# A change to a kernel

A Trainium2 kernel in Tile for eight cores. Each change is traced through the code before it is run; then its result is given, and at the end why.

## The inputs

From the reference program:

~~~python
D_MODEL = 1024
BATCH = 1
SEQ = 1024
DEPTH = 1
D_MIX = D_MODEL
CONV_GROUPS = 4
CONV_WIDTH = D_MIX // 4
CONV_K = 3
SB_HEADS = 6
SB_HEAD_DIM = 64
SB_WIDTH = SB_HEADS * SB_HEAD_DIM
SB_BLOCK = 128
GLA_HEADS = 4
GLA_WIDTH = D_MIX - CONV_WIDTH - SB_WIDTH
GLA_DV = GLA_WIDTH // GLA_HEADS
GLA_DK = GLA_DV // 2
GLA_KEY_WIDTH = GLA_HEADS * GLA_DK
GLA_GATE_RANK = 16
GLA_GATE_NORM = 16.0
GLA_CHUNK = 64
PROJ_SIZES = (CONV_WIDTH, CONV_WIDTH, CONV_WIDTH,
              SB_WIDTH, SB_WIDTH, SB_WIDTH,
              GLA_KEY_WIDTH, GLA_KEY_WIDTH, GLA_WIDTH, GLA_WIDTH, GLA_GATE_RANK)
D_PROJ = 3 * CONV_WIDTH + 3 * SB_WIDTH + 2 * GLA_KEY_WIDTH + 2 * GLA_WIDTH + GLA_GATE_RANK
N_EXPERTS = 16
N_GROUPS = 4
EXPERTS_PER_GROUP = N_EXPERTS // N_GROUPS
TOP_K = 2
D_EXPERT = 512
ALPHA = (2 * DEPTH) ** 0.25
BETA = (8 * DEPTH) ** -0.25
LN_EPS = 1e-5
RMS_EPS = 1e-6
kernel_name = "hybrid_conv_sb_gla_grouped_moe_deepnorm"
_drawn_inputs = setup_float32
def setup_float32(seed: int = 0) -> dict:
    key = jax.random.key(0)
    ks = jax.random.split(key, 20)
    f32 = jnp.float32
    nrm = lambda k, shape, s: jax.random.normal(k, shape, f32) * s
    x = nrm(ks[0], (BATCH, SEQ, D_MODEL), 1.0)
    w_in = nrm(ks[1], (DEPTH, D_MODEL, D_PROJ), D_MODEL ** -0.5)
    conv_w = nrm(ks[2], (DEPTH, CONV_K, CONV_WIDTH), CONV_K ** -0.5)
    conv_b = nrm(ks[3], (DEPTH, CONV_WIDTH), 0.01)
    gla_w_gate2 = nrm(ks[4], (DEPTH, GLA_GATE_RANK, GLA_KEY_WIDTH), GLA_GATE_RANK ** -0.5)
    gla_b_gate = nrm(ks[5], (DEPTH, GLA_KEY_WIDTH), 0.01)
    gla_norm_w = 1.0 + nrm(ks[6], (DEPTH, GLA_DV), 0.01)
    w_out = nrm(ks[7], (DEPTH, D_MIX, D_MODEL), D_MIX ** -0.5 * BETA)
    ln1_g = 1.0 + nrm(ks[8], (DEPTH, D_MODEL), 0.01)
    ln1_b = nrm(ks[9], (DEPTH, D_MODEL), 0.01)
    router_w = nrm(ks[10], (D_MODEL, N_EXPERTS), D_MODEL ** -0.5)
    router_bias = nrm(ks[11], (N_EXPERTS,), 0.01)
    w1 = nrm(ks[12], (DEPTH, N_EXPERTS, D_MODEL, D_EXPERT), D_MODEL ** -0.5)
    w3 = nrm(ks[13], (DEPTH, N_EXPERTS, D_MODEL, D_EXPERT), D_MODEL ** -0.5)
    w2 = nrm(ks[14], (DEPTH, N_EXPERTS, D_EXPERT, D_MODEL), D_EXPERT ** -0.5 * BETA)
    ln2_g = 1.0 + nrm(ks[15], (DEPTH, D_MODEL), 0.01)
    ln2_b = nrm(ks[16], (DEPTH, D_MODEL), 0.01)
    return {"x": x, "w_in": w_in, "conv_w": conv_w, "conv_b": conv_b,
            "gla_w_gate2": gla_w_gate2, "gla_b_gate": gla_b_gate, "gla_norm_w": gla_norm_w,
            "w_out": w_out, "ln1_g": ln1_g, "ln1_b": ln1_b,
            "router_w": router_w, "router_bias": router_bias,
            "w1": w1, "w3": w3, "w2": w2, "ln2_g": ln2_g, "ln2_b": ln2_b}
def setup_float32(seed=0):
    import zlib
    import numpy as np
    out = dict(_drawn_inputs(seed))
    spreads = {}
    factors = {'conv_b': 6.544, 'gla_b_gate': 7.431, 'gla_norm_w': 5.377, 'ln2_g': 5.728, 'ln2_b': 5.715}
    for name, (base, spread) in spreads.items():
        noise = np.random.default_rng([zlib.crc32(name.encode()), seed]).standard_normal(out[name].shape)
        drawn = base * np.exp(spread * noise) if base else spread * noise
        out[name] = __import__('jax').numpy.asarray(drawn.astype(out[name].dtype))
    for name, factor in factors.items():
        out[name] = (out[name] * factor).astype(out[name].dtype)
    return out
def setup_inputs():
    return {k: jnp.asarray(v).astype(jnp.bfloat16) for k, v in setup_float32(0).items()}
~~~

## The kernel

This version passes the check below. Parts that the changes do not touch are left out, as marked.

~~~python
import math
import numpy as np
import ml_dtypes
import concourse.bass as bass
from concourse import mybir
bf = mybir.dt.bfloat16
f32 = mybir.dt.float32
u32 = mybir.dt.uint32
ALU = mybir.AluOpType
ACT = mybir.ActivationFunctionType
AX = mybir.AxisListType
RG = [list(range(8))]
ALPHA = 2 ** 0.25
CAP = 160
TAIL = CAP - 128
def input_shard_spec():
    return {}
def _const_table():
    p = np.arange(128)[:, None]
    f = np.arange(128)[None, :]
    cols = {}
    parts = []
    def add(name, a):
        cols[name] = (sum(x.shape[1] for x in parts), a.shape[1])
        parts.append(a.astype(np.float32))
    add("lneg", -(p >= f).astype(np.float32))
    add("oneneg", -np.ones((128, 128)))
    add("ltri", (p < f))
    add("ones", np.ones((128, 128)))
    add("mgla", ((p <= f) & (p // 64 == f // 64)))
    add("slots", np.broadcast_to(np.arange(256)[None], (128, 256)))
    idx = np.zeros((128, 8, 3))
    idx[:, :, 0] = np.arange(128)[:, None]
    idx[:, :, 1] = 128 * np.arange(8)[None]
    idx[:, :, 2] = 1
    add("idx", idx.reshape(128, 24))
    tie = (np.arange(4)[None, :] < np.arange(4)[:, None]).astype(np.float32)
    add("tie", np.broadcast_to(np.tile(tie.reshape(1, 16), (1, 4)), (128, 64)))
    tbl = np.concatenate(parts, 1)
    return tbl.astype(ml_dtypes.bfloat16), cols
def _diag_table():
    p = np.arange(128)[:, None, None]
    r = np.arange(8)[None, :, None]
    i = np.arange(16)[None, None, :]
    return (p < 8 * i + r).astype(np.float32).astype(ml_dtypes.bfloat16)
def kernel(tc, ins, outs):
    nc = tc.nc
    V, S, P, T, SY = nc.vector, nc.scalar, nc.gpsimd, nc.tensor, nc.sync
    x = ins["x"][0]
    w_in = ins["w_in"][0].rearrange("(k p) c -> p k c", p=128)
    out = outs[0][0]
    pid = nc.partition_id()
    ctab, ccol = _const_table()
    c_dram = nc.inline_tensor(ctab, name="ctab")
    i_dram = nc.inline_tensor(np.eye(128, dtype=np.float32).astype(ml_dtypes.bfloat16), name="itab")
    d_dram = nc.inline_tensor(_diag_table(), name="dtab")
    from contextlib import ExitStack
    es = ExitStack()
    sb = es.enter_context(tc.sbuf_pool(name="sb", bufs=1))
    ps = es.enter_context(tc.psum_pool(name="ps", bufs=1))
    dr = es.enter_context(tc.tile_pool(name="dr", bufs=1, space=bass.MemoryType.DRAM))
    def t(shape, dt, name, **k):
        return sb.tile(shape, dt, name=name, tag=k.pop("tag", name), **k)
    def pt(name, shape=(128, 512), dt=f32, tag="ps", bufs=7):
        return ps.tile(list(shape), dt, name=name, tag=tag, bufs=bufs)
    ET = mybir.EngineType
    ms_ = es.enter_context(tc.manual_schedule(engines={ET.PE, ET.Activation, ET.DVE, ET.SP}))
    S.preload_act_table_set("softplus")
    ct = t([128, ctab.shape[1]], bf, "ct")
    idt = t([128, 128], bf, "idt")
    xs = t([128, 8, 1024], bf, "xs", tag="big0")
    xv = x.rearrange("(b p) d -> p b d", p=128)
    SY.dma_start(out=idt[:], in_=i_dram[:, :])
    SY.dma_start(out=xs[:, 0:1, :], in_=xv[:, 0:1, :])
    SY.dma_start(out=xs[:, 1:2, :], in_=xv[:, 1:2, :])
    SY.dma_start(out=xs[:, 2:4, :], in_=xv[:, 2:4, :])
    ident = idt[:]
    def C(name):
        o, n = ccol[name]
        return ct[:, o:o + n]
    h = pid // 2
    odd = pid % 2
    oth = pid + 1 - 2 * odd
    wA = t([128, 8, 96], bf, "wA")
    wB = t([128, 8, 112], bf, "wB")
    wC = t([128, 8, 112], bf, "wC")
    wV = t([128, 8, 192], bf, "wV")
    P.memset(wC[:, :, 48:64], 0.0)
    def wl(eng, dst, start, n):
        eng.dma_start(out=dst, in_=w_in[:, :, bass.ds(start, n)])
    for j in range(3):
        wl(SY, wB[:, :, 16 * j:16 * j + 16], 1152 + 128 * j + 16 * pid, 16)
        wl(SY, wB[:, :, 48 + 16 * j:64 + 16 * j], 768 + 128 * j + 16 * pid, 16)
    SY.dma_start(out=wB[:, :, 96:112], in_=w_in[:, :, 3072:3088])
    SY.dma_start(out=xs[:, 4:6, :], in_=xv[:, 4:6, :])
    SY.dma_start(out=xs[:, 6:8, :], in_=xv[:, 6:8, :])
    wl(SY, wV[:, :, 0:48], 1536 + 48 * pid, 48)
    wl(SY, wV[:, :, 48:96], 2304 + 48 * pid, 48)
    wl(SY, wV[:, :, 96:144], 2304 + 48 * oth, 48)
    wl(SY, wV[:, :, 144:192], 2688 + 48 * pid, 48)
    wg2 = t([128, 48], bf, "wg2")
    SY.dma_start(out=wg2[96:112, :], in_=ins["gla_w_gate2"][0][:, bass.ds(48 * h, 48)])
    prm = t([64, 8], f32, "prm")
    prb = t([64, 8], bf, "prb")
    P.memset(prb[:], 0.0)
    SY.dma_start(out=prb[0:48, 0:1], in_=ins["gla_b_gate"][0:1, bass.ds(48 * h, 48)].rearrange("o p -> p o"))
    SY.dma_start(out=prb[0:32, 2:5], in_=ins["conv_w"][0][:, bass.ds(32 * pid, 32)].rearrange("j p -> p j"),
                 allow_slow_non_contiguous=True)
    SY.dma_start(out=prb[0:32, 5:6], in_=ins["conv_b"][0:1, bass.ds(32 * pid, 32)].rearrange("o p -> p o"))
    P.tensor_copy(out=prm[:], in_=prb[:])
    P.tensor_scalar_mul(out=prm[:, 0:1], in0=prm[:, 0:1], scalar1=-1.0)
    dw = t([32, 3, 32], bf, "dw")
    for j in range(3):
        P.tensor_scalar_mul(out=dw[:, j, :], in0=ident[0:32, 0:32], scalar1=prm[0:32, 2 + j:3 + j])
    eps6 = t([128, 2], f32, "eps6")
    P.memset(eps6[:, 0:1], 1e-6)
    P.memset(eps6[:, 1:2], 1e-5)
    dmask = t([128, 1, 16], bf, "dmask")
    SY.dma_start(out=dmask[:], in_=d_dram[:, bass.ds(pid, 1), :])
    wl(SY, wC[:, :, 0:48], 1920 + 48 * h, 48)
    wl(SY, wC[:, :, 64:112], 2112 + 48 * h, 48)
    SY.dma_start(out=ct[:], in_=c_dram[:, :])
    for j in range(3):
        wl(SY, wA[:, :, 32 * j:32 * j + 32], 256 * j + 32 * pid, 32)
    nwb = t([128, 48], bf, "nwb")
    SY.dma_start(out=nwb[:], in_=ins["gla_norm_w"][0:1, bass.ds(48 * odd, 48)].to_broadcast((128, 48)))
    nw = t([128, 48], f32, "nw")
    P.tensor_copy(out=nw[:], in_=nwb[:])
    gate_t = t([1, 64], bf, "gate_t")
    def after(ap, j):
        SY.dma_start(out=gate_t[:, 8 * j:8 * j + 8], in_=ap)
    wz = t([128, 512], bf, "wz")
    V.memset(wz[:], 0.0)
    wps_ = pt("warm")
    for j in range(7):
        T.matmul(wps_[:], lhsT=wz[:, 0:128], rhs=wz[:], start=True, stop=True)
    xT = t([128, 8, 1024], bf, "xT", tag="big1")
    kT = t([112, 1024], bf, "kT")
    qT = t([96, 8, 128], bf, "qT")
    def proj_half(wt, m, name, hf):
        pp = pt(f"{name}{hf}")
        for k in range(8):
            T.matmul(pp[0:m, :], lhsT=wt[:, k, 0:m], rhs=xT[:, k, 512 * hf:512 * hf + 512],
                     start=(k == 0), stop=(k == 7))
        return pp
    def tr(b):
        pp = pt(f"xtp{b}", (128, 8, 128), bf)
        for k in range(8):
            T.transpose(pp[:, k, :], xs[:, b, 128 * k:128 * k + 128], ident)
        if b % 2:
            V.tensor_copy(out=xT[:, :, 128 * b:128 * b + 128], in_=pp[:])
        else:
            S.copy(out=xT[:, :, 128 * b:128 * b + 128], in_=pp[:])
    def kq_out(pp, hf):
        sl = slice(512 * hf, 512 * hf + 512)
        S.copy(out=kT[:, sl], in_=pp[0:112, :])
        V.tensor_scalar_mul(out=qT[:, :, 64 * hf:64 * hf + 64], in0=pp[0:96, :].rearrange("p (i r) -> p r i", r=8), scalar1=0.125)
    for b in range(4):
# ... lines 159 to 166 left out
    kq_out(pk1, 1)
    kA = t([128, 3, 1024], bf, "kA", tag="big0")
    qA = t([128, 3, 128], bf, "qA")
    vA = t([128, 8, 8, 48], bf, "vA")
# ... lines 171 to 173 left out
    th = t([128, 8, 48], f32, "th")
    spg = t([48, 1024], f32, "spg", tag="f3")
    rst = t([48, 16, 64], bf, "rst")
    P.memset(rst[:], 1.0)
    P.memset(rst[:, :, 0:1], 0.0)
    bc = t([48, 1024], f32, "bc", tag="f4")
    def values_proj(b):
        pp = pt(f"pV{b}", (128, 2, 192))
        for bb in range(2):
            for k in range(8):
                T.matmul(pp[:, bb, :], lhsT=xT[:, k, 128 * (b + bb):128 * (b + bb) + 128], rhs=wV[:, k, :],
                         start=(bb == 0 and k == 0), stop=(k == 7), skip_group_check=True)
        return pp
    for hf in range(2):
        pp = pt(f"pg{hf}")
        T.matmul(pp[0:48, :], lhsT=wg2[96:112, :], rhs=kT[96:112, 512 * hf:512 * hf + 512], start=True, stop=True)
        S.activation(out=spg[:, 512 * hf:512 * hf + 512], in_=pp[0:48, :], func=ACT.Softplus, scale=-1.0, bias=prm[0:48, 0:1])
    V.tensor_tensor_scan(out=bc[:], data0=rst[:].rearrange("p c j -> p (c j)"), data1=spg[:], initial=0.0, op0=ALU.mult, op1=ALU.add)
    for b in range(0, 8, 2):
        pp = values_proj(b)
        if b in (2, 4):
            S.copy(out=vall[:, b:b + 2, :], in_=pp[:])
        else:
            V.tensor_copy(out=vall[:, b:b + 2, :], in_=pp[:])
    S.activation(out=th[:], in_=vall[:, :, 144:192], func=ACT.Softplus, scale=-1.0)
    with tc.collective(replica_groups=RG, shared_outs=[kA[:], qA[:], vA[:]], sems=3) as cc:
        a = cc.remote_dma_broadcast_einops(kA[:], kT[0:48, :], remote_sem=cc.sems[0], repeat="R (j d) f -> S (R d) j f", sizes={"d": 16})
        b_ = cc.remote_dma_broadcast_einops(qA[:], qT[48:96], remote_sem=cc.sems[1], rearrange="R (j d) S i -> S (R d) j i", sizes={"d": 16})
        c_ = cc.remote_dma_broadcast_einops(vA[:], vall[:, :, 0:48], remote_sem=cc.sems[2], repeat="R p t c -> S p t R c")
        cc.wait_inc(cc.sems[0], a, acquire=[kA[:]])
        cc.wait_inc(cc.sems[1], b_, acquire=[qA[:]])
        cc.wait_inc(cc.sems[2], c_, acquire=[vA[:]])
    P.tensor_tensor(out=sg[:], in0=vall[:, :, 144:192], in1=nw[:].unsqueeze(1).to_broadcast((128, 8, 48)), op=ALU.mult)
    w_out = ins["w_out"][0]
    xo = t([128, 1024], bf, "xo")
    wo1 = t([128, 3, 1024], bf, "wo1")
# ... lines 210 to 214 left out
    lnames = ("ln1_g", "ln1_b", "ln2_g", "ln2_b")
    w1 = t([128, 2, 8, 512], bf, "w1")
    w3 = t([128, 2, 8, 512], bf, "w3")
    w2 = t([128, 2, 4, 1024], bf, "w2")
    wdst = {"w1": w1, "w3": w3, "w2": w2}
    def wload(e, name):
        sv = ins[name][0][bass.ds(pid + 8 * e, 1)].rearrange("o (k p) f -> p (o k) f", p=128)
        kk = sv.shape[1]
        for q in range(0, kk, kk // 2):
            SY.dma_start(out=wdst[name][:, e, q:q + kk // 2, :], in_=sv[:, q:q + kk // 2, :])
    def lnload(j):
        SY.dma_start(out=lnp[:, j, :], in_=ins[lnames[j]][0:1, :].to_broadcast((128, 1024)))
    after(kA[0:1, 0, 0:8], 0)
    SY.dma_start(out=wo1[:], in_=w_out[256:640, :].rearrange("(k p) d -> p k d", p=128))
    after(vA[0:1, 0, 0, 0:8], 1)
    for j in range(5):
        src = w_out[640:1024, :].rearrange("(R j d) c -> j R d c", j=3, d=16)[j] if j < 3 else \
            w_out[0:256, :].rearrange("(R j d) c -> j R d c", j=2, d=16)[j - 3]
        SY.dma_start(out=wo2[:, j, :], in_=src)
    SY.dma_start(out=xo[:], in_=x.rearrange("(i r) d -> i r d", r=8)[:, bass.ds(pid, 1), :].rearrange("i r d -> i (r d)"))
    SY.dma_start(out=rwb[:], in_=ins["router_w"].rearrange("(k p) e -> p k e", p=128))
    SY.dma_start(out=rbb[:], in_=ins["router_bias"][None, :].to_broadcast((128, 16)))
    lnload(0)
    lnload(1)
    def zmm(dsts, kb, n):
        for j in range(3):
            for g in range(2):
                T.matmul(dsts[g][:, j, :], lhsT=kA[64 * g:64 * g + 64, j, 128 * kb:128 * kb + 128],
                         rhs=qA[64 * g:64 * g + 64, j, 128 - n:128], start=(j == 0), stop=False, skip_group_check=True)
    sp = [[None] * 8 for _ in range(2)]
    Q = [[None] * 8 for _ in range(2)]
# ... lines 246 to 264 left out
    S.activation(out=E_m[:], in_=bc[:], func=ACT.Exp, scale=1.0 / 16)
    S.activation(out=E_p[:], in_=bc[:], func=ACT.Exp, scale=-1.0 / 16)
    S.activation(out=th[:], in_=th[:], func=ACT.Exp, scale=-1.0)
    dec = t([112, 16], f32, "dec")
    P.tensor_copy(out=dec[0:48, :], in_=E_p[:].rearrange("p (c j) -> p c j", j=64)[:, :, 63])
    P.tensor_copy(out=dec[64:112, :], in_=E_p[:].rearrange("p (c j) -> p c j", j=64)[:, :, 63])
    P.tensor_tensor(out=sg[:], in0=sg[:], in1=th[:], op=ALU.mult)
# ... lines 272 to 282 left out
        P.tensor_copy(out=dec0[o:o + 48, :, 1:16], in_=dec[o:o + 48, 1:16].unsqueeze(1).to_broadcast((48, 48, 15)))
    P.memset(kvS[32:64, :, :], 0.0)
    def g_ki(hf, pp):
        sl = slice(512 * hf, 512 * hf + 512)
        V.tensor_tensor(out=ki[:, sl], in0=pp[64:112, :], in1=E_m[:, sl], op=ALU.mult)
        V.tensor_tensor(out=ke[:, 8 * hf:8 * hf + 8, :], in0=ki[:, sl].rearrange("p (c j) -> p c j", j=64),
                        in1=dec[0:48, 8 * hf:8 * hf + 8].unsqueeze(2).to_broadcast((48, 8, 64)), op=ALU.mult)
    def g_qi(hf, pp):
        sl = slice(512 * hf, 512 * hf + 512)
        V.scalar_tensor_tensor(out=qi[0:48, sl], in0=pp[0:48, :], scalar=48 ** -0.5, in1=E_p[:, sl], op0=ALU.mult, op1=ALU.mult)
    def g_keT(hf):
        pp = pt(f"keTp{hf}", (128, 4, 48), bf)
        for b in range(4):
            c = 8 * hf + 2 * b
            T.transpose(pp[:, b, :], ke[:, c:c + 2, :].rearrange("p c j -> p (c j)"), ident[0:48, 0:48])
        V.tensor_copy(out=keT[:, 4 * hf:4 * hf + 4, :], in_=pp[:])
    def g_scores(b4):
        pp = pt(f"sc{b4}", (128, 4, 128))
        for bb in range(4):
            sl = slice(128 * (4 * b4 + bb), 128 * (4 * b4 + bb) + 128)
            T.matmul(pp[:, bb, :], lhsT=ki[:, sl], rhs=qi[0:48, sl], start=True, stop=True, skip_group_check=True)
        V.scalar_tensor_tensor(out=sc[:, 4 * b4:4 * b4 + 4, :], in0=pp[:], scalar=3e38,
                               in1=C("mgla").unsqueeze(1).to_broadcast((128, 4, 128)), op0=ALU.min, op1=ALU.mult)
    def g_qi2():
        S.copy(out=qi[64:112, :], in_=qi[0:48, :])
    def g_kv(c4):
        pp = [pt(f"kv{c4}{par}", (128, 2, 96)) for par in range(2)]
        for c in range(4 * c4, 4 * c4 + 4):
            o = 64 * (c % 2)
            T.matmul(pp[c % 2][0:48, (c % 4) // 2, :], lhsT=keT[o:o + 64, c // 2, :], rhs=vG[o:o + 64, c // 2, :], start=True, stop=True,
                     skip_group_check=True)
        for par in range(2):
            for half in range(2):
                S.copy(out=kvS[64 * half:64 * half + 48, :, 4 * c4 + par:4 * c4 + 4:2].rearrange("p e c -> p c e"),
                       in_=pp[par][0:48, :, 48 * half:48 * half + 48])
    def g_chain():
        V.tensor_tensor_scan(out=st[:].rearrange("p e c -> p (e c)"), data0=dec0[:].rearrange("p e c -> p (e c)"),
                             data1=kvS[:].rearrange("p e c -> p (e c)"), initial=0.0, op0=ALU.mult, op1=ALU.add)
# ... lines 321 to 341 left out
    def g_norm(hf, pp):
        hs = slice(4 * hf, 4 * hf + 4)
        for half in range(2):
            S.activation(out=o2[:, hs, 48 * half:48 * half + 48], in_=pp[half][:], func=ACT.Square)
        V.tensor_tensor(out=yg0[:, hs, :], in0=pp[0][:], in1=sg[:, hs, :], op=ALU.mult)
        V.tensor_reduce(out=ms[:, hs], in_=o2[:, hs, :], axis=AX.X, op=ALU.add)
        S.activation(out=ms[:, hs], in_=ms[:, hs], func=ACT.Ln, scale=1.0 / 96, bias=eps6[:, 0:1])
        S.activation(out=ms[:, hs], in_=ms[:, hs], func=ACT.Exp, scale=-0.5)
        V.tensor_tensor(out=yg[:, hs, :], in0=yg0[:, hs, :], in1=ms[:, hs].unsqueeze(2).to_broadcast((128, 4, 48)), op=ALU.mult)
    def g_fin(hf):
        pp = pt(f"ygT{hf}", (48, 4, 128), bf)
        for bb in range(4):
            T.transpose(pp[:, bb, :], yg[:, 4 * hf + bb, :], ident)
        src = pp[:].rearrange("p b (i r) -> p r (b i)", r=8)
        (S.copy if hf else V.tensor_copy)(out=ymg[:, :, 64 * hf:64 * hf + 64], in_=src)
# ... lines 357 to 361 left out
    def c_in(hf, pp):
        sl = slice(512 * hf, 512 * hf + 512)
        S.copy(out=hb[:, sl], in_=pp[0:64, :])
        V.tensor_tensor(out=u[:, 2 + 512 * hf:514 + 512 * hf], in0=pp[64:96, :], in1=hb[0:32, sl], op=ALU.mult)
    def c_taps(hf):
        pp = pt(f"cv{hf}")
        for j in range(3):
            T.matmul(pp[0:32, :], lhsT=dw[:, j, :], rhs=u[:, 2 - j + 512 * hf:514 - j + 512 * hf], start=(j == 0), stop=(j == 2))
        return pp
    def c_out(hf, pp):
        V.scalar_tensor_tensor(out=ymc[:, :, 64 * hf:64 * hf + 64].rearrange("p r i -> p i r"), in0=pp[0:32, :].rearrange("p (i r) -> p i r", r=8),
                               scalar=prm[0:32, 5:6], in1=hb[32:64, 512 * hf:512 * hf + 512].rearrange("p (i r) -> p i r", r=8),
                               op0=ALU.add, op1=ALU.mult)
    po = ps.tile([128, 3, 128], f32, name="po", tag="po", bufs=1)
    aT = {}
    def weights(kb):
        n = 128 - 16 * kb
        wps = [pt(f"w{g}{kb}", (128, 3, n)) for g in range(2)]
        zmm(wps, kb, n)
        for g in range(2):
            T.matmul(wps[g][:], lhsT=C("lneg"), rhs=sp[g][kb][:], start=False, stop=(kb == 7), skip_group_check=True)
            if kb < 7:
                T.matmul(wps[g][:, :, 16:n], lhsT=C("oneneg"), rhs=Q[g][kb][:], start=False, stop=True, skip_group_check=True)
            a_ = sb.tile([128, 3, n], bf, name=f"aT{g}{kb}", tag=f"aT{g}", bufs=3)
            S.activation(out=a_[:], in_=wps[g][:], func=ACT.Exp)
            aT[g, kb] = a_
    def amask(kb):
        for g in range(2):
            a_ = aT[g, kb]
            V.scalar_tensor_tensor(out=a_[:, :, 0:16], in0=a_[:, :, 0:16], scalar=2.0, in1=dmask[:].to_broadcast((128, 3, 16)),
                                   op0=ALU.min, op1=ALU.mult)
    def values(kb):
        n = 128 - 16 * kb
        for j in range(3):
            for g in range(2):
                hh = 2 * j + g
                T.matmul(po[64 * g:64 * g + 64, j, 128 - n:128],
                         lhsT=vA[:, kb, :, :].rearrange("p r c -> p (r c)")[:, 64 * hh:64 * hh + 64], rhs=aT[g, kb][:, j, :],
                         start=(kb == 0 and j == 0), stop=(kb == 7), skip_group_check=True)
    gc = [proj_half(wC, 112, "pC", hf) for hf in range(2)]
    g_ki(0, gc[0])
# ... lines 403 to 416 left out
    g_chain()
    after(ki[0:1, 0:8], 5)
    wload(0, "w1")
    amask(1)
    g_scores(0)
# ... lines 422 to 436 left out
    c_out(1, cv1)
    after(st[0:1, 0, 0:8], 6)
    wload(0, "w3")
    g_fin(0)
    g_fin(1)
    with tc.collective(replica_groups=RG, shared_outs=[ya[:]], sems=2) as cc:
        a = cc.remote_dma_broadcast_einops(ya[:, 3:5, :], ymc[:], remote_sem=cc.sems[0], rearrange="R (j d) S f -> S (R d) j f", sizes={"d": 16})
        b_ = cc.remote_dma_broadcast_einops(ya[:, 0:3, :], ymg[:], remote_sem=cc.sems[1], rearrange="R (j d) S f -> S (R d) j f", sizes={"d": 16})
        cc.wait_inc(cc.sems[0], a, acquire=[ya[:, 3:5, :]])
        cc.wait_inc(cc.sems[1], b_, acquire=[ya[:, 0:3, :]])
    weights(3)
    values(2)
    amask(3)
    P.tensor_copy(out=rw[:], in_=rwb[:])
# ... lines 451 to 456 left out
    V.tensor_copy(out=ys[:], in_=po[:])
    after(ya[0:1, 0, 0:8], 2)
    wload(1, "w1")
    x1 = t([128, 1024], f32, "x1", tag="f1")
    stats = t([128, 2, 6], f32, "stats")
    mv = t([128, 2], f32, "mv")
    mix = [pt(f"mix{hf}") for hf in range(2)]
    for hf in range(2):
        sl = slice(512 * hf, 512 * hf + 512)
        for k in range(3):
            T.matmul(mix[hf][:], lhsT=ys[:, k, :], rhs=wo1[:, k, sl], start=(k == 0), stop=False)
    for hf in range(2):
        sl = slice(512 * hf, 512 * hf + 512)
        for k in (3, 4, 0, 1, 2):
            T.matmul(mix[hf][:], lhsT=ya[:, k, :], rhs=wo2[:, k, sl], start=False, stop=(k == 2))
        V.scalar_tensor_tensor(out=x1[:, sl], in0=xo[:, sl], scalar=ALPHA, in1=mix[hf][:], op0=ALU.mult, op1=ALU.add)
        V.bn_stats(out=stats[:, hf, :], in_=x1[:, sl])
    def rstd_of(mvt, rstd):
        V.bn_aggr(out=mvt[:], in_=stats[:].rearrange("p a s -> p (a s)"))
        S.activation(out=rstd[:], in_=mvt[:, 1:2], func=ACT.Ln, bias=eps6[:, 1:2])
        S.activation(out=rstd[:], in_=rstd[:], func=ACT.Exp, scale=-0.5)
    def ln_half(src, mvt, rstd, g, b, dst, sl):
        V.scalar_tensor_tensor(out=src[:, sl], in0=src[:, sl], scalar=mvt[:, 0:1], in1=lnp[:, g, sl], op0=ALU.subtract, op1=ALU.mult)
        V.scalar_tensor_tensor(out=dst[:, sl], in0=src[:, sl], scalar=rstd[:, 0:1], in1=lnp[:, b, sl], op0=ALU.mult, op1=ALU.add)
    rstd1 = t([128, 1], f32, "rstd1")
    rstd_of(mv, rstd1)
    x1b = t([128, 1024], bf, "x1b", tag="f5")
    x1T = t([128, 8, 128], f32, "x1T", tag="f2")
    idf = t([128, 128], f32, "idf", tag="qi")
    P.tensor_copy(out=idf[:], in_=ident)
    pl = pt("pl")
    for hf in range(2):
        sl = slice(512 * hf, 512 * hf + 512)
        ln_half(x1, mv, rstd1, 0, 1, x1, sl)
        S.copy(out=x1b[:, sl], in_=x1[:, sl])
    for hf in range(2):
        pp = pt(f"x1T{hf}", (128, 4, 128))
        for k in range(4):
            kk = 4 * hf + k
            T.transpose(pp[:, k, :], x1[:, 128 * kk:128 * kk + 128], idf[:])
        (V.tensor_copy if hf else S.copy)(out=x1T[:, 4 * hf:4 * hf + 4, :], in_=pp[:])
    for k in range(8):
        T.matmul(pl[:, 0:16], lhsT=x1T[:, k, :], rhs=rw[:, k, :], start=(k == 0), stop=(k == 7))
    x1d = dr.tile([8, 128, 1024], bf, name="x1d")
    with tc.collective(replica_groups=RG, shared_outs=[x1d[:]], sems=1) as cc:
        a = cc.remote_dma_broadcast_einops(x1d[:], x1b[:], remote_sem=cc.sems[0], repeat="R p f -> S R p f")
        cc.wait_inc(cc.sems[0], a, acquire=[x1d[:]])
    score = t([128, 16], f32, "score")
    S.activation(out=score[:], in_=pl[:, 0:16], func=ACT.Exp, scale=-1.0)
    V.tensor_scalar_add(out=score[:], in0=score[:], scalar1=1.0)
    V.reciprocal(out=score[:], in_=score[:])
    sel = t([128, 4, 4], f32, "sel")
    V.tensor_tensor(out=sel[:].rearrange("p g e -> p (g e)"), in0=score[:], in1=rbb[:], op=ALU.add)
    tie = C("tie").rearrange("p (g i j) -> p g i j", g=4, i=4)
    def rank(src, n, name):
        gt = t([128, n, 4, 4], f32, name + "gt")
        eq = t([128, n, 4, 4], f32, name + "eq")
        rk = t([128, n, 4], f32, name + "rk")
        si = src.unsqueeze(3).to_broadcast((128, n, 4, 4))
        sj = src.unsqueeze(2).to_broadcast((128, n, 4, 4))
        V.tensor_tensor(out=gt[:], in0=sj, in1=si, op=ALU.is_gt)
        V.tensor_tensor(out=eq[:], in0=sj, in1=si, op=ALU.is_equal)
        V.tensor_tensor(out=eq[:], in0=eq[:], in1=tie[:, 0:n], op=ALU.mult)
        V.tensor_tensor(out=gt[:], in0=gt[:], in1=eq[:], op=ALU.add)
        V.tensor_reduce(out=rk[:], in_=gt[:], axis=AX.X, op=ALU.add)
        return rk
    rk = rank(sel[:], 4, "re")
    top = t([128, 4, 4], f32, "top")
    V.tensor_scalar(out=top[:], in0=rk[:], scalar1=1.5, scalar2=None, op0=ALU.is_lt)
    tsel = t([128, 4, 4], f32, "tsel")
    V.tensor_tensor(out=tsel[:], in0=top[:], in1=sel[:], op=ALU.mult)
    gs = t([128, 1, 4], f32, "gs")
    V.tensor_reduce(out=gs[:].rearrange("p o g -> p (o g)"), in_=tsel[:], axis=AX.X, op=ALU.add)
    rg = rank(gs[:], 1, "rg")
    gm = t([128, 4], f32, "gm")
    V.tensor_scalar(out=gm[:], in0=rg[:].rearrange("p o g -> p (o g)"), scalar1=0.5, scalar2=None, op0=ALU.is_lt)
    V.tensor_tensor(out=top[:], in0=top[:], in1=gm[:].unsqueeze(2).to_broadcast((128, 4, 4)), op=ALU.mult)
    gate = t([128, 16], f32, "gate")
    V.tensor_tensor(out=gate[:], in0=top[:].rearrange("p g e -> p (g e)"), in1=score[:], op=ALU.mult)
    gsum = t([128, 1], f32, "gsum")
    V.tensor_reduce(out=gsum[:], in_=gate[:], axis=AX.X, op=ALU.add)
    V.reciprocal(out=gsum[:], in_=gsum[:])
    gsnd = t([128, 8, 2, 2], f32, "gsnd")
    V.tensor_scalar_mul(out=gsnd[:, :, :, 0].rearrange("p s e -> p e s"), in0=gate[:].rearrange("p (e s) -> p e s", e=2), scalar1=gsum[:, 0:1])
    V.tensor_copy(out=gsnd[:, :, :, 1].rearrange("p s e -> p e s"), in_=top[:].rearrange("p g e -> p (g e)").rearrange("p (e s) -> p e s", e=2))
    ga_ = t([128, 8, 4], f32, "ga_")
    with tc.collective(replica_groups=RG, shared_outs=[ga_[:]], sems=1) as cc:
        a = cc.remote_dma_broadcast_einops(ga_[:], gsnd[:].rearrange("p s e c -> p s (e c)"), remote_sem=cc.sems[0], rearrange="R p S c -> S p R c")
        cc.wait_inc(cc.sems[0], a, acquire=[ga_[:]])
    G = ga_[:].rearrange("p r (e c) -> p e r c", e=2)
    mk = t([128, 2, 8], bf, "mk")
    V.tensor_copy(out=mk[:], in_=G[:, :, :, 1])
    after(mk[0:1, 0, :], 4)
    wload(1, "w3")
    wload(0, "w2")
    ydr = dr.tile([1024, 1024], bf, name="ydr")
    zt = t([128, 1024], bf, "zt")
    P.memset(zt[:], 0.0)
    mc = t([128, 2, 8], bf, "mc")
    V.memset(mc[:], 0.0)
    for r in range(1, 8):
        V.tensor_tensor(out=mc[:, :, r:r + 1], in0=mc[:, :, r - 1:r], in1=mk[:, :, r - 1:r], op=ALU.add)
    pp = pt("pos")
    T.matmul(pp[:, 0:16], lhsT=C("ltri"), rhs=mk[:].rearrange("p e r -> p (e r)"), start=True, stop=False)
    T.matmul(pp[:, 0:16], lhsT=C("ones"), rhs=mc[:].rearrange("p e r -> p (e r)"), start=False, stop=True)
    pos = t([128, 16], f32, "pos")
    big = t([128, 16], f32, "big")
    V.tensor_scalar(out=big[:], in0=mk[:].rearrange("p e r -> p (e r)"), scalar1=-4096.0, scalar2=4096.0, op0=ALU.mult, op1=ALU.add)
    V.tensor_tensor(out=pos[:], in0=pp[:, 0:16], in1=big[:], op=ALU.add)
    ir = t([128, 2, 8, 5], bf, "ir")
    for e in range(2):
        V.tensor_copy(out=ir[:, e, :, 0:3], in_=C("idx").rearrange("p (r c) -> p r c", c=3))
    V.tensor_copy(out=ir[:, :, :, 3], in_=G[:, :, :, 0])
    V.tensor_tensor(out=ir[:, :, :, 4], in0=G[:, :, :, 0], in1=ir[:, :, :, 3], op=ALU.subtract)
    pA_ = pt("il", (128, 3, 5))
    oh = t([128, 2, 8, CAP], bf, "oh", tag="vA")
    for e in range(2):
        for r in range(8):
            V.tensor_scalar(out=oh[:, e, r, :], in0=C("slots")[:, 0:CAP], scalar1=pos[:, 8 * e + r:8 * e + r + 1], scalar2=None, op0=ALU.is_equal)
    for e in range(2):
        for r in range(8):
            T.matmul(pA_[:, e, :], lhsT=oh[:, e, r, 0:128], rhs=ir[:, e, r, :], start=(e == 0 and r == 0), stop=(r == 7), skip_group_check=True)
    pB_ = pt("il2", (128, 5))
    for e in range(2):
        for r in range(8):
            T.matmul(pB_[TAIL * e:TAIL * e + TAIL, :], lhsT=oh[:, e, r, 128:CAP], rhs=ir[:, e, r, :], start=(r == 0), stop=(r == 7), skip_group_check=True)
    il = t([128, 3, 5], f32, "il_s")
    P.memset(il[:], 0.0)
    V.tensor_copy(out=il[:, 0:2, :], in_=pA_[:, 0:2, :])
    V.tensor_copy(out=il[0:2 * TAIL, 2, :], in_=pB_[0:2 * TAIL, :])
    rowf = t([128, 3], f32, "rowf")
    gts = t([128, 3], f32, "gts")
    V.tensor_tensor(out=rowf[:], in0=il[:, :, 0], in1=il[:, :, 1], op=ALU.add)
    gi = t([128, 3], u32, "gi")
    V.tensor_copy(out=gi[:], in_=rowf[:])
    inv = t([128, 3], f32, "inv")
    V.tensor_scalar(out=inv[:], in0=il[:, :, 2], scalar1=-4096.0, scalar2=4096.0, op0=ALU.mult, op1=ALU.add)
    V.tensor_tensor(out=inv[:], in0=inv[:], in1=rowf[:], op=ALU.add)
    si = t([128, 3], u32, "si")
    V.tensor_copy(out=si[:], in_=inv[:])
    V.tensor_tensor(out=gts[:], in0=il[:, :, 3], in1=il[:, :, 4], op=ALU.add)
    x1rows = x1d[:].rearrange("r p f -> (r p) f")
    xeT = t([128, 2, 8, CAP], bf, "xeT", tag="wo1")
    for j in range(3):
        xe = t([128, 1024], bf, f"xe{j}", tag=("wV", "kT", "sc")[j])
        m = 128 if j < 2 else 2 * TAIL
        P.indirect_dma_start(out=xe[0:m, :], out_offset=None, in_=x1rows,
                             in_offset=bass.IndirectOffsetOnAxis(ap=gi[0:m, j:j + 1], axis=0))
        xe_last = xe
        pp = pt(f"xeT{j}", (128, 8, 128), bf)
        for k in range(8):
            T.transpose(pp[:, k, 0:m], xe[0:m, 128 * k:128 * k + 128], ident[0:m, 0:m])
        if j < 2:
            (S.copy if j else V.tensor_copy)(out=xeT[:, j, :, 0:128], in_=pp[:])
        else:
            V.tensor_copy(out=xeT[:, 0, :, 128:CAP], in_=pp[:, :, 0:TAIL])
            S.copy(out=xeT[:, 1, :, 128:CAP], in_=pp[:, :, TAIL:2 * TAIL])
    after(xe_last[0:1, 0:8], 3)
    wload(1, "w2")
    for q in range(8):
        SY.dma_start(out=ydr[128 * q:128 * q + 128, :], in_=zt[:])
    lnload(2)
    lnload(3)
    hT = t([128, 2, 4, CAP], bf, "hT", tag="vall")
    for e in range(2):
        for f in range(4):
            p1 = pt(f"h1{e}{f}")
            p3 = pt(f"h3{e}{f}")
            for k in range(8):
                T.matmul(p1[:, 0:CAP], lhsT=w1[:, e, k, 128 * f:128 * f + 128], rhs=xeT[:, e, k, :], start=(k == 0), stop=(k == 7))
            for k in range(8):
                T.matmul(p3[:, 0:CAP], lhsT=w3[:, e, k, 128 * f:128 * f + 128], rhs=xeT[:, e, k, :], start=(k == 0), stop=(k == 7))
            si_ = sb.tile([128, CAP], f32, name=f"sl{e}{f}", tag="sl", bufs=2)
            S.activation(out=si_[:], in_=p1[:, 0:CAP], func=ACT.Silu)
            V.tensor_tensor(out=hT[:, e, f, :], in0=si_[:], in1=p3[:, 0:CAP], op=ALU.mult)
    for j in range(3):
        ye = t([128, 1024], bf, f"ye{j}", tag=("f4", "f6", "f3")[j])
        m = 128 if j < 2 else 2 * TAIL
        for hf in range(2):
            pp = pt(f"y{j}{hf}")
            sl = slice(512 * hf, 512 * hf + 512)
            if j < 2:
                for f in range(4):
                    T.matmul(pp[:], lhsT=hT[:, j, f, 0:128], rhs=w2[:, j, f, sl], start=(f == 0), stop=(f == 3))
            else:
                for f in range(4):
                    for e in range(2):
                        T.matmul(pp[TAIL * e:TAIL * e + TAIL, :], lhsT=hT[:, e, f, 128:CAP], rhs=w2[:, e, f, sl], start=(f == 0), stop=(f == 3),
                                 skip_group_check=True)
            if hf:
                S.activation(out=ye[0:m, sl], in_=pp[0:m, :], func=ACT.Copy, scale=gts[0:m, j:j + 1])
            else:
                V.tensor_scalar_mul(out=ye[0:m, sl], in0=pp[0:m, :], scalar1=gts[0:m, j:j + 1])
        P.indirect_dma_start(out=ydr[:], out_offset=bass.IndirectOffsetOnAxis(ap=si[0:m, j:j + 1], axis=0), in_=ye[0:m, :], in_offset=None,
                             bounds_check=1023, oob_is_err=False)
    yin = t([128, 8, 1024], bf, "yin", tag="big1")
    with tc.collective(replica_groups=RG, shared_outs=[yin[:]], sems=1) as cc:
        a = cc.remote_dma_broadcast_einops(yin[:], ydr[:], remote_sem=cc.sems[0], rearrange="R (S p) f -> S p R f")
        cc.wait_inc(cc.sems[0], a, acquire=[yin[:]])
    x2 = t([128, 1024], f32, "x2", tag="f0")
    for hf in range(2):
        sl = slice(512 * hf, 512 * hf + 512)
        pp = pt(f"cmb{hf}")
        for r in range(8):
            T.matmul(pp[:], lhsT=ident, rhs=yin[:, r, sl], start=(r == 0), stop=(r == 7))
        V.scalar_tensor_tensor(out=x2[:, sl], in0=x1[:, sl], scalar=ALPHA, in1=pp[:], op0=ALU.mult, op1=ALU.add)
        V.bn_stats(out=stats[:, hf, :], in_=x2[:, sl])
    mv2 = t([128, 2], f32, "mv2")
    rstd2 = t([128, 1], f32, "rstd2")
    ob = t([128, 1024], bf, "ob", tag="zt")
    rstd_of(mv2, rstd2)
    for hf in range(2):
        ln_half(x2, mv2, rstd2, 2, 3, ob, slice(512 * hf, 512 * hf + 512))
    fin = t([128, 8, 1024], bf, "fin", tag="big0")
    with tc.collective(replica_groups=RG, shared_outs=[fin[:]], sems=1) as cc:
        a = cc.remote_dma_broadcast_einops(fin[:], ob[:], remote_sem=cc.sems[0], repeat="R p f -> S p R f")
        cc.wait_inc(cc.sems[0], a, acquire=[fin[:]])
    SY.dma_start(out=out.rearrange("(i r) d -> i r d", r=8), in_=fin[:])
    es.close()
~~~

## The check

Each version is built for the chip and then run in the instruction-level simulator with its race detector on. The run must end, and the outputs must be finite and agree with the reference within bounds. A version can fail by a data race, a semaphore race, a deadlock, NaN or inf, wrong values, a read of memory that it has not written, or a refusal by the build. The simulator fills memory that was never written with NaN and refuses most reads of bytes that still belong to an earlier tile. Tile gives a tile its slot at its first write; tiles of one tag take their slots in the order in which the code first writes them, while other ready work may be reordered; a deadlock over slots is found when the kernel is built. The race detector takes semaphore waits and drains, with what follows from them, as order. Queue order serves between TensorE's matmuls and transposes, except in the row-tile case below; on another engine it does not order a compute instruction's write after an earlier compute instruction's read, whatever the distance. It also counts as data races, when nothing orders them, two engines on one PSUM bank and 32-partition quadrant, reads included; two matmuls from different row tiles of one tiling mode into one bank and quadrant; and two Pool instructions in which different Q7 cores both read or both write the same 16 partitions, the cores being counted from each operand's start partition. A wait on an engine's compute instruction covers its earlier compute instructions. Most reads of SBUF or PSUM bytes last written under another tensor's name are refused, padding included.

## Change 1, to the kernel above

~~~diff
--- before.py
+++ after.py
@@ -3,6 +3,8 @@
 import ml_dtypes
 import concourse.bass as bass
 from concourse import mybir
+from concourse.libnrt import PhysicalAddress, get_dma_mask_from_physical
+from concourse.replica_groups import logical_to_physical_core_id
 bf = mybir.dt.bfloat16
 f32 = mybir.dt.float32
 u32 = mybir.dt.uint32
@@ -25,7 +27,7 @@
         parts.append(a.astype(np.float32))
     add("lneg", -(p >= f).astype(np.float32))
     add("oneneg", -np.ones((128, 128)))
-    add("ltri", (p < f))
+    add("rst8", np.broadcast_to(np.tile((np.arange(8) > 0), 2)[None], (128, 16)))
     add("ones", np.ones((128, 128)))
     add("mgla", ((p <= f) & (p // 64 == f // 64)))
     add("slots", np.broadcast_to(np.arange(256)[None], (128, 256)))
@@ -64,7 +66,8 @@
     def pt(name, shape=(128, 512), dt=f32, tag="ps", bufs=7):
         return ps.tile(list(shape), dt, name=name, tag=tag, bufs=bufs)
     ET = mybir.EngineType
-    ms_ = es.enter_context(tc.manual_schedule(engines={ET.PE, ET.Activation, ET.DVE, ET.SP}))
+    order = ExitStack()
+    order.enter_context(tc.manual_schedule(engines={ET.PE, ET.Activation, ET.DVE, ET.SP}))
     S.preload_act_table_set("softplus")
     ct = t([128, ctab.shape[1]], bf, "ct")
     idt = t([128, 128], bf, "idt")
@@ -549,127 +552,173 @@
     after(mk[0:1, 0, :], 4)
     wload(1, "w3")
     wload(0, "w2")
-    ydr = dr.tile([1024, 1024], bf, name="ydr")
+    ydr = [dr.tile([1024, 512], bf, name=f"ydr{hf}") for hf in range(2)]
     zt = t([128, 1024], bf, "zt")
     P.memset(zt[:], 0.0)
-    mc = t([128, 2, 8], bf, "mc")
-    V.memset(mc[:], 0.0)
-    for r in range(1, 8):
-        V.tensor_tensor(out=mc[:, :, r:r + 1], in0=mc[:, :, r - 1:r], in1=mk[:, :, r - 1:r], op=ALU.add)
+    inc = t([128, 2, 8], bf, "inc")
+    V.tensor_tensor_scan(out=inc[:].rearrange("p e r -> p (e r)"), data0=C("rst8"), data1=mk[:].rearrange("p e r -> p (e r)"), initial=0.0,
+                         op0=ALU.mult, op1=ALU.add)
     pp = pt("pos")
-    T.matmul(pp[:, 0:16], lhsT=C("ltri"), rhs=mk[:].rearrange("p e r -> p (e r)"), start=True, stop=False)
-    T.matmul(pp[:, 0:16], lhsT=C("ones"), rhs=mc[:].rearrange("p e r -> p (e r)"), start=False, stop=True)
-    pos = t([128, 16], f32, "pos")
-    big = t([128, 16], f32, "big")
-    V.tensor_scalar(out=big[:], in0=mk[:].rearrange("p e r -> p (e r)"), scalar1=-4096.0, scalar2=4096.0, op0=ALU.mult, op1=ALU.add)
-    V.tensor_tensor(out=pos[:], in0=pp[:, 0:16], in1=big[:], op=ALU.add)
+    T.matmul(pp[:, 0:16], lhsT=C("lneg"), rhs=mk[:].rearrange("p e r -> p (e r)"), start=True, stop=False)
+    T.matmul(pp[:, 0:16], lhsT=C("ones"), rhs=inc[:].rearrange("p e r -> p (e r)"), start=False, stop=True)
     ir = t([128, 2, 8, 5], bf, "ir")
     for e in range(2):
-        V.tensor_copy(out=ir[:, e, :, 0:3], in_=C("idx").rearrange("p (r c) -> p r c", c=3))
+        P.tensor_copy(out=ir[:, e, :, 0:3], in_=C("idx").rearrange("p (r c) -> p r c", c=3))
     V.tensor_copy(out=ir[:, :, :, 3], in_=G[:, :, :, 0])
     V.tensor_tensor(out=ir[:, :, :, 4], in0=G[:, :, :, 0], in1=ir[:, :, :, 3], op=ALU.subtract)
-    pA_ = pt("il", (128, 3, 5))
+    pos = t([128, 16], f32, "pos")
+    V.tensor_copy(out=pos[:], in_=pp[:, 0:16])
+    mkf = t([128, 16], f32, "mkf")
+    V.tensor_copy(out=mkf[:], in_=mk[:].rearrange("p e r -> p (e r)"))
+    pA_ = pt("il", (128, 2, 5))
+    pB_ = pt("il2", (128, 5))
     oh = t([128, 2, 8, CAP], bf, "oh", tag="vA")
     for e in range(2):
         for r in range(8):
-            V.tensor_scalar(out=oh[:, e, r, :], in0=C("slots")[:, 0:CAP], scalar1=pos[:, 8 * e + r:8 * e + r + 1], scalar2=None, op0=ALU.is_equal)
-    for e in range(2):
-        for r in range(8):
-            T.matmul(pA_[:, e, :], lhsT=oh[:, e, r, 0:128], rhs=ir[:, e, r, :], start=(e == 0 and r == 0), stop=(r == 7), skip_group_check=True)
-    pB_ = pt("il2", (128, 5))
+            (P if r % 4 == 3 else V).tensor_scalar(out=oh[:, e, r, :], in0=C("slots")[:, 0:CAP], scalar1=pos[:, 8 * e + r:8 * e + r + 1],
+                                                   scalar2=mkf[:, 8 * e + r:8 * e + r + 1], op0=ALU.is_equal, op1=ALU.mult)
     for e in range(2):
         for r in range(8):
             T.matmul(pB_[TAIL * e:TAIL * e + TAIL, :], lhsT=oh[:, e, r, 128:CAP], rhs=ir[:, e, r, :], start=(r == 0), stop=(r == 7), skip_group_check=True)
+            T.matmul(pA_[:, e, :], lhsT=oh[:, e, r, 0:128], rhs=ir[:, e, r, :], start=(e == 0 and r == 0), stop=(r == 7), skip_group_check=True)
     il = t([128, 3, 5], f32, "il_s")
     P.memset(il[:], 0.0)
-    V.tensor_copy(out=il[:, 0:2, :], in_=pA_[:, 0:2, :])
+    V.tensor_copy(out=il[:, 0:2, :], in_=pA_[:])
     V.tensor_copy(out=il[0:2 * TAIL, 2, :], in_=pB_[0:2 * TAIL, :])
+    gts = t([128, 3], f32, "gts")
+    gi = t([128, 3], u32, "gi")
+    V.tensor_tensor(out=gi[:], in0=il[:, :, 0], in1=il[:, :, 1], op=ALU.add)
     rowf = t([128, 3], f32, "rowf")
-    gts = t([128, 3], f32, "gts")
-    V.tensor_tensor(out=rowf[:], in0=il[:, :, 0], in1=il[:, :, 1], op=ALU.add)
-    gi = t([128, 3], u32, "gi")
-    V.tensor_copy(out=gi[:], in_=rowf[:])
-    inv = t([128, 3], f32, "inv")
-    V.tensor_scalar(out=inv[:], in0=il[:, :, 2], scalar1=-4096.0, scalar2=4096.0, op0=ALU.mult, op1=ALU.add)
-    V.tensor_tensor(out=inv[:], in0=inv[:], in1=rowf[:], op=ALU.add)
+    V.scalar_tensor_tensor(out=rowf[:], in0=il[:, :, 2], scalar=-4096.0, in1=il[:, :, 0], op0=ALU.mult, op1=ALU.add)
     si = t([128, 3], u32, "si")
-    V.tensor_copy(out=si[:], in_=inv[:])
+    V.scalar_tensor_tensor(out=si[:], in0=rowf[:], scalar=4096.0, in1=il[:, :, 1], op0=ALU.add, op1=ALU.add)
     V.tensor_tensor(out=gts[:], in0=il[:, :, 3], in1=il[:, :, 4], op=ALU.add)
     x1rows = x1d[:].rearrange("r p f -> (r p) f")
+    order.close()
+    order.enter_context(tc.manual_schedule(engines={ET.PE, ET.Activation, ET.DVE, ET.SP, ET.Pool}))
+    S.preload_act_table_set("silu_and_others")
     xeT = t([128, 2, 8, CAP], bf, "xeT", tag="wo1")
-    for j in range(3):
+    xes = {}
+    for j in (2, 0, 1):
         xe = t([128, 1024], bf, f"xe{j}", tag=("wV", "kT", "sc")[j])
         m = 128 if j < 2 else 2 * TAIL
         P.indirect_dma_start(out=xe[0:m, :], out_offset=None, in_=x1rows,
                              in_offset=bass.IndirectOffsetOnAxis(ap=gi[0:m, j:j + 1], axis=0))
-        xe_last = xe
+        xes[j] = xe
+    after(xes[1][0:1, 0:8], 3)
+    wload(1, "w2")
+    for hf in range(2):
+        SY.dma_start(out=ydr[hf][:].rearrange("(p a) f -> p a f", p=128), in_=zt[:, 0:512].unsqueeze(1).to_broadcast((128, 8, 512)))
+    lnload(2)
+    lnload(3)
+    def dispatch(j):
+        m = 128 if j < 2 else 2 * TAIL
         pp = pt(f"xeT{j}", (128, 8, 128), bf)
         for k in range(8):
-            T.transpose(pp[:, k, 0:m], xe[0:m, 128 * k:128 * k + 128], ident[0:m, 0:m])
+            T.transpose(pp[:, k, 0:m], xes[j][0:m, 128 * k:128 * k + 128], ident[0:m, 0:m])
         if j < 2:
             (S.copy if j else V.tensor_copy)(out=xeT[:, j, :, 0:128], in_=pp[:])
         else:
             V.tensor_copy(out=xeT[:, 0, :, 128:CAP], in_=pp[:, :, 0:TAIL])
-            S.copy(out=xeT[:, 1, :, 128:CAP], in_=pp[:, :, TAIL:2 * TAIL])
-    after(xe_last[0:1, 0:8], 3)
-    wload(1, "w2")
-    for q in range(8):
-        SY.dma_start(out=ydr[128 * q:128 * q + 128, :], in_=zt[:])
-    lnload(2)
-    lnload(3)
+            V.tensor_copy(out=xeT[:, 1, :, 128:CAP], in_=pp[:, :, TAIL:2 * TAIL])
     hT = t([128, 2, 4, CAP], bf, "hT", tag="vall")
-    for e in range(2):
+    def hidden(e, f):
+        p1 = pt(f"h1{e}{f}")
+        p3 = pt(f"h3{e}{f}")
+        for k in range(8):
+            T.matmul(p1[:, 0:CAP], lhsT=w1[:, e, k, 128 * f:128 * f + 128], rhs=xeT[:, e, k, :], start=(k == 0), stop=(k == 7))
+        for k in range(8):
+            T.matmul(p3[:, 0:CAP], lhsT=w3[:, e, k, 128 * f:128 * f + 128], rhs=xeT[:, e, k, :], start=(k == 0), stop=(k == 7))
+        si_ = sb.tile([128, CAP], f32, name=f"sl{e}{f}", tag="sl", bufs=2)
+        S.activation(out=si_[:], in_=p1[:, 0:CAP], func=ACT.Silu)
+        V.tensor_tensor(out=hT[:, e, f, :], in0=si_[:], in1=p3[:, 0:CAP], op=ALU.mult)
+    dispatch(2)
+    dispatch(0)
+    hidden(0, 0)
+    dispatch(1)
+    for f in range(1, 4):
+        hidden(0, f)
+    for f in range(4):
+        hidden(1, f)
+    yin_t = t([128, 2, 8, 512], bf, "yin", tag="big1")
+    yin = [yin_t[:, hf] for hf in range(2)]
+    ye = [t([128, 1024], bf, f"ye{j}", tag=("f4", "f6", "f3")[j]) for j in range(3)]
+    scat = []
+    def expert_out(j, hf):
+        m = 128 if j < 2 else 2 * TAIL
+        pp = pt(f"y{j}{hf}")
+        sl = slice(512 * hf, 512 * hf + 512)
         for f in range(4):
-            p1 = pt(f"h1{e}{f}")
-            p3 = pt(f"h3{e}{f}")
-            for k in range(8):
-                T.matmul(p1[:, 0:CAP], lhsT=w1[:, e, k, 128 * f:128 * f + 128], rhs=xeT[:, e, k, :], start=(k == 0), stop=(k == 7))
-            for k in range(8):
-                T.matmul(p3[:, 0:CAP], lhsT=w3[:, e, k, 128 * f:128 * f + 128], rhs=xeT[:, e, k, :], start=(k == 0), stop=(k == 7))
-            si_ = sb.tile([128, CAP], f32, name=f"sl{e}{f}", tag="sl", bufs=2)
-            S.activation(out=si_[:], in_=p1[:, 0:CAP], func=ACT.Silu)
-            V.tensor_tensor(out=hT[:, e, f, :], in0=si_[:], in1=p3[:, 0:CAP], op=ALU.mult)
-    for j in range(3):
-        ye = t([128, 1024], bf, f"ye{j}", tag=("f4", "f6", "f3")[j])
+            if j < 2:
+                T.matmul(pp[:], lhsT=hT[:, j, f, 0:128], rhs=w2[:, j, f, sl], start=(f == 0), stop=(f == 3))
+            else:
+                for e in range(2):
+                    T.matmul(pp[TAIL * e:TAIL * e + TAIL, :], lhsT=hT[:, e, f, 128:CAP], rhs=w2[:, e, f, sl], start=(f == 0), stop=(f == 3),
+                             skip_group_check=True)
+        if (j + hf) % 2:
+            S.activation(out=ye[j][0:m, sl], in_=pp[0:m, :], func=ACT.Copy, scale=gts[0:m, j:j + 1])
+        else:
+            V.tensor_scalar_mul(out=ye[j][0:m, sl], in0=pp[0:m, :], scalar1=gts[0:m, j:j + 1])
+    def scatter(j, hf):
         m = 128 if j < 2 else 2 * TAIL
+        i = P.indirect_dma_start(out=ydr[hf][:], out_offset=bass.IndirectOffsetOnAxis(ap=si[0:m, j:j + 1], axis=0),
+                                 in_=ye[j][0:m, 512 * hf:512 * hf + 512], in_offset=None, bounds_check=1023, oob_is_err=False)
+        i = getattr(i, "ins", i)
+        for (o, h2) in scat:
+            if h2 == hf:
+                tc.declare_no_dep(i, o, reason="the rows of different slots are distinct")
+        scat.append((i, hf))
+    x2 = t([128, 1024], f32, "x2", tag="f0")
+    with tc.collective(replica_groups=RG, shared_outs=[yin[0], yin[1]], sems=2) as cc:
+        def send(hf):
+            a = cc.remote_dma_broadcast_einops(yin[hf], ydr[hf][:], remote_sem=cc.sems[hf], rearrange="R (S p) f -> S p R f")
+            cc.wait_inc(cc.sems[hf], a, acquire=[yin[hf]])
         for hf in range(2):
-            pp = pt(f"y{j}{hf}")
-            sl = slice(512 * hf, 512 * hf + 512)
-            if j < 2:
-                for f in range(4):
-                    T.matmul(pp[:], lhsT=hT[:, j, f, 0:128], rhs=w2[:, j, f, sl], start=(f == 0), stop=(f == 3))
-            else:
-                for f in range(4):
-                    for e in range(2):
-                        T.matmul(pp[TAIL * e:TAIL * e + TAIL, :], lhsT=hT[:, e, f, 128:CAP], rhs=w2[:, e, f, sl], start=(f == 0), stop=(f == 3),
-                                 skip_group_check=True)
-            if hf:
-                S.activation(out=ye[0:m, sl], in_=pp[0:m, :], func=ACT.Copy, scale=gts[0:m, j:j + 1])
-            else:
-                V.tensor_scalar_mul(out=ye[0:m, sl], in0=pp[0:m, :], scalar1=gts[0:m, j:j + 1])
-        P.indirect_dma_start(out=ydr[:], out_offset=bass.IndirectOffsetOnAxis(ap=si[0:m, j:j + 1], axis=0), in_=ye[0:m, :], in_offset=None,
-                             bounds_check=1023, oob_is_err=False)
-    yin = t([128, 8, 1024], bf, "yin", tag="big1")
-    with tc.collective(replica_groups=RG, shared_outs=[yin[:]], sems=1) as cc:
-        a = cc.remote_dma_broadcast_einops(yin[:], ydr[:], remote_sem=cc.sems[0], rearrange="R (S p) f -> S p R f")
-        cc.wait_inc(cc.sems[0], a, acquire=[yin[:]])
-    x2 = t([128, 1024], f32, "x2", tag="f0")
+            for j in (2, 0, 1):
+                expert_out(j, hf)
+        scatter(2, 0)
+        scatter(0, 0)
+        scatter(1, 0)
+        scatter(2, 1)
+        scatter(0, 1)
+        send(0)
+        scatter(1, 1)
+        send(1)
+    S.preload_act_table_set("natural_log_exp_and_others")
     for hf in range(2):
         sl = slice(512 * hf, 512 * hf + 512)
         pp = pt(f"cmb{hf}")
         for r in range(8):
-            T.matmul(pp[:], lhsT=ident, rhs=yin[:, r, sl], start=(r == 0), stop=(r == 7))
+            T.matmul(pp[:], lhsT=ident, rhs=yin[hf][:, r, :], start=(r == 0), stop=(r == 7))
         V.scalar_tensor_tensor(out=x2[:, sl], in0=x1[:, sl], scalar=ALPHA, in1=pp[:], op0=ALU.mult, op1=ALU.add)
         V.bn_stats(out=stats[:, hf, :], in_=x2[:, sl])
     mv2 = t([128, 2], f32, "mv2")
     rstd2 = t([128, 1], f32, "rstd2")
     ob = t([128, 1024], bf, "ob", tag="zt")
+    fin = t([128, 8, 1024], bf, "fin", tag="big0")
     rstd_of(mv2, rstd2)
+    with tc.collective(replica_groups=RG, shared_outs=[fin[:]], sems=2) as cc:
+        for hf in range(2):
+            sl = slice(512 * hf, 512 * hf + 512)
+            ln_half(x2, mv2, rstd2, 2, 3, ob, sl)
+        for arm in tc.SwitchCoreId([ET.Pool], n=128):
+            rank = arm.logical % 8
+            phys = [logical_to_physical_core_id(arm.logical - rank + r, arm.node_id_4) for r in range(8)]
+            root = PhysicalAddress.from_phys(phys[0], node_id=arm.node_id_4)
+            masks = [get_dma_mask_from_physical(phys[r], phys[0]) for r in range(8)]
+            if rank == 0:
+                cc.wait_entry_barrier(synchronizes=[fin[:]])
+                for hf in range(2):
+                    cc.wait_inc(cc.sems[hf], sum(m.bit_count() for m in masks[1:]), acquire=[fin[:, :, 512 * hf:512 * hf + 512]])
+            else:
+                for hf in range(2):
+                    sl = slice(512 * hf, 512 * hf + 512)
+                    cc.remote_dma(fin[:, rank, sl], ob[:, sl], remote_sem=cc.sems[hf], pid=root.pnc, routing_id=root.rid,
+                                  dma_engine_mask=masks[rank])
+    ov = out.rearrange("(i r) d -> i r d", r=8)
     for hf in range(2):
-        ln_half(x2, mv2, rstd2, 2, 3, ob, slice(512 * hf, 512 * hf + 512))
-    fin = t([128, 8, 1024], bf, "fin", tag="big0")
-    with tc.collective(replica_groups=RG, shared_outs=[fin[:]], sems=1) as cc:
-        a = cc.remote_dma_broadcast_einops(fin[:], ob[:], remote_sem=cc.sems[0], repeat="R p f -> S p R f")
-        cc.wait_inc(cc.sems[0], a, acquire=[fin[:]])
-    SY.dma_start(out=out.rearrange("(i r) d -> i r d", r=8), in_=fin[:])
+        sl = slice(512 * hf, 512 * hf + 512)
+        SY.dma_start(out=ov[:, 0, sl], in_=ob[:, sl])
+        SY.dma_start(out=ov[:, 1:8, sl], in_=fin[:, 1:8, sl])
+    order.close()
     es.close()
~~~

### Trace

1. Hunks in order.
- Imports of physical-address helpers.
- Table: `ltri` (128 columns) becomes `rst8` (16 columns).
- `ms_` becomes the stack `order`.
- `ydr` becomes two DRAM tiles [1024, 512].
- `mc` becomes the scan `inc`; `big` goes; `mkf` comes; part of `ir` and a quarter of `oh` move to Pool.
- `pA_` shrinks to (128, 2, 5); the `pA_` and `pB_` matmuls interleave.
- `gi`, `rowf` and `si` are recomputed.
- Pool joins the manual order; two table preloads come in.
- Gathers run 2, 0, 1; `dispatch`, `hidden`, `expert_out` and `scatter` are reordered; `declare_no_dep` comes in.
- `yin` is split in halves with two semaphores.
- The final broadcast becomes a gather to rank 0; the output DMA takes column 0 from `ob` and 1:8 from `fin`.

2. Is the slot position still exclusive? `lneg` is -(p >= f), so its matmul gives minus the picks at p >= f in block r. `ones` with `inc` gives all picks through block r. The sum is all picks before r plus those at p < f. `rst8` is 0 at columns 0 and 8, so the scan restarts at e = 1. For r = 0, f = 0: total minus total is 0. For r = 7, f = 127: everything earlier, less nothing extra. `inc` is at most 8, exact in bf16. The arithmetic matches the removed form.

3. Without `big`, does an unpicked token claim a slot? Its `pos` may equal a slot number, but `op1=ALU.mult` with `mkf` at the same (e, r) gives 0. `pos` and `mkf` are both fp32, and the Trainium skill, on scalar operands of the Vector engine, requires the two pointer scalars to share a dtype. Pool's r = 3 and 7 read only SBUF: `pos` has been copied out of PSUM. All operands start at partition 0, so the Q7 cores keep their own partitions. Closed.

4. Do interleaved groups clear each other's bits? `pB_` and `pA_` are two tiles, each in its own bank. In `pB_`, e = 0 writes partitions 0–31 and e = 1 writes 32–63, different quadrants, each with a start at r = 0. In `pA_` only e = 0, r = 0 starts; e = 1 writes columns 5–9 with bits clear and overwrites. The Trainium skill's page on PSUM gives the zero region as the bank times the written quadrants, so both forms hold. All contractions span 128 rows, so no row tiles differ.

5. Index arithmetic. Occupied slot, row 128*7+127: il0 = 127, il1 = 896, il2 = 1; `rowf` = -3969, `si` = 127 + 896 = 1023. Empty: 0 + 4096 + 0 = 4096, over `bounds_check=1023`, skipped. `gi` for an empty slot is 0, a legal row. `il[64:128, 2, :]` is zeroed by the memset. Correct.

6. Do the new preloads or the second ordering scope lose work? Silu runs after its set, Copy is in every set, and Ln and Exp follow `natural_log_exp_and_others`. The first scope closes and the next opens with no instruction between. Pool order is gathers, scatters, sends. The zero fill waits through `after(xes[1]...)` on gather 1, which is ahead of all scatters, so no cycle forms there.

7. Do `xeT` and `hT` have their bytes before use? `dispatch(2)` writes 128:160 of both experts, `dispatch(0)` writes 0:128 of expert 0, then `hidden(0, 0)` reads 0:160. `dispatch(1)` precedes every `hidden(1, f)`. The j = 2 transpose fills columns 0:64 and its two copies read 0:32 and 32:64.

8. Can scatters collide without their edges? A token picks two experts of one group of four; a core holds pid and pid + 8, in different groups. A token therefore has at most one slot on a core, and empty slots are out of bounds, so the declared rows are distinct. The first scatter of each `ydr[hf]` waits for its zero fill on Pool, and later Pool scatters issue after that wait. That the read in `send(hf)` keeps edges to all three scatters is builder bookkeeping outside the printed lines.

9. Are the return halves ordered? `yin[0]` and `yin[1]` are disjoint 512-column planes with `sems[0]` and `sems[1]`. Each core issues `send(0)` before waiting for the others' half 0, then scatter(1, 1) and `send(1)`. All eight follow the same order, so neither wait closes a cycle. `cmb` reads `yin[hf][:, r, :]`, matching the 512 columns.

10. Who writes `fin` on each core? The old broadcast filled all eight planes everywhere. Now rank 0 waits for seven senders, with a count summed over `masks[1:]`. Rank 1 sends `fin[:, 1, sl]` with `pid=root.pnc`, rank 4 plane 4, rank 7 plane 7, all into rank 0's memory. On rank 0, planes 1..7 are filled, plane 0 is not read, and `ov[:, 0, sl]` comes from `ob`: complete there.

11. Does the output DMA also run on ranks 1..7? `SY.dma_start(out=ov[:, 1:8, sl], in_=fin[:, 1:8, sl])` stands outside the arms, under no core condition. On rank 3, the arm's two sends write rank 0's plane 3; no core targets rank 3's `fin`. Its 8 * 1024 * 2 = 16384 bytes per partition lie in tag `big0`, previously `xs` (16384 bytes) and `kA` (6144 bytes). Planes 1..7 start at byte 2048, so the DMA there takes bytes last written as `kA` or `xs`.

12. Does any wait or write close step 11? `wait_inc(... acquire=[fin...])` sits only in the rank 0 arm, and a wait would write nothing anyway. `shared_outs=[fin[:]]` offers the buffer to peers, but no printed line delivers data to ranks 1..7. The read stays. Should the declaration transfer ownership unseen, those cores would emit leftover values, harmful only if their outputs count.

13. Weighing: routing, dispatch, scatter rows and the split return hold on the printed lines. The fault met on every schedule is that seven cores read `fin` planes written under another tile's name. The dropped edges of step 8 are only a possible race. The forecast is a refused read of another tile's bytes at the final store, with some doubt over how the collective marks its shared output.

Verdict before the run: it reads memory that it has not written, or goes out of bounds (chance of passing: 37 in 100).

### Result

The version read memory that it had not written, or went out of bounds.

~~~text
concourse.bass_interp.WorkerFailure: Worker process crashed during simulation: 2 (exit code 1), 3 (exit code 1), 4 (exit code 1), 5 (exit code 1), 6 (exit code 1), 7 (exit code 1), 8 (exit code 1)
Worker 2 raised RuntimeError: Attempt to read data for sbuf tensor fin_1514 (id: 166) accessed memory that's potentially conflicting with
- xs_114 (line 65, id: 8)
- kA_282 (line 65, id: 26)
(The other w
~~~

## Why change 1 failed

Another version passed the same check. Against the failing version:

~~~diff
--- before.py
+++ after.py
@@ -605,6 +605,8 @@
         P.indirect_dma_start(out=xe[0:m, :], out_offset=None, in_=x1rows,
                              in_offset=bass.IndirectOffsetOnAxis(ap=gi[0:m, j:j + 1], axis=0))
         xes[j] = xe
+    fin = t([128, 8, 1024], bf, "fin", tag="big0")
+    P.memset(fin[:], 0.0)
     after(xes[1][0:1, 0:8], 3)
     wload(1, "w2")
     for hf in range(2):
@@ -695,7 +697,6 @@
     mv2 = t([128, 2], f32, "mv2")
     rstd2 = t([128, 1], f32, "rstd2")
     ob = t([128, 1024], bf, "ob", tag="zt")
-    fin = t([128, 8, 1024], bf, "fin", tag="big0")
     rstd_of(mv2, rstd2)
     with tc.collective(replica_groups=RG, shared_outs=[fin[:]], sems=2) as cc:
         for hf in range(2):
~~~

In the final collective only the ranks other than 0 send, and each send, `cc.remote_dma(fin[:, rank, sl], ob[:, sl], ..., pid=root.pnc, routing_id=root.rid, ...)`, lands in rank 0's `fin`. No instruction delivers bytes into `fin` on the other seven cores. Yet `SY.dma_start(out=ov[:, 1:8, sl], in_=fin[:, 1:8, sl])` stands after the arms and runs on every core. There it reads 7 planes from slot `big0`, last written as `xs` and then `kA`. Worker 2's message names exactly `fin`, `xs` and `kA`; seven workers, 2 to 8, crash, which fits rank 0 being the one that was filled. The deciding rule is the check's: most reads of SBUF or PSUM bytes last written under another tensor's name are refused, and this DMA's read of `fin` is one.

The repair is `P.memset(fin[:], 0.0)` with the tile moved ahead of it. Every core then writes all of `fin` under its own name. That makes the read defined; ranks 1 to 7 still store zeros in rows 1 to 7 of each group, so their `out` is not the full result, and the passing run shows that this is accepted.

On a chip the stale read would not fault; those cores would store leftover bytes in `out`. Whether anything uses their `out` is not printed, so harm is unclear.

The trace in hindsight. The forecast was right, by the right cause. Steps 10 and 11 decided it: plane senders all target rank 0, and the output DMA has no core condition; the 16384 and 6144 bytes and the offset 2048 recount correctly.

Step 9 is false in "Each core issues `send(0)` before waiting for the others' half 0, then scatter(1, 1)" as a Pool wait: `cc.wait_inc` by default only declares a count and holds no engine; later accesses of `yin[hf]` wait. Its finding of no cycle stands.

The result settles step 12's doubt: `shared_outs` does not make the unwritten planes readable. Step 8 rested partly on unseen builder bookkeeping; the passing version keeps those `declare_no_dep` calls and passes in the simulator. Step 6 is false in "Pool order is gathers, scatters, sends": the code puts `send(0)` ahead of `scatter(1, 1)`, as step 9 says; its finding of no cycle stands.

To carry over. When a broadcast becomes a gather to one rank, check each unconditional reader of the destination on the ranks that receive nothing, and whether their slot holds an earlier tile's bytes.
